# A change to a kernel

A Trainium2 kernel in Tile. Each change is traced through the code before it is run; then its result is given, and at the end why.

## The inputs

From the reference program:

~~~python
D_MODEL = 1024
BATCH = 1
SEQ = 256
DEPTH = 4
GRID_W = 64
CTX_LEN = 256
N_MIXERS = 3
ALPHA = (2 * DEPTH) ** 0.25
BETA = (8 * DEPTH) ** -0.25
LN_EPS = 1e-5
SCAN_BLOCK = 128
S5_GROUP = 16
S5_GROUPS = D_MODEL // S5_GROUP
S5_STATE = 64
ML_INNER = 2 * D_MODEL
ML_HEADS = 4
ML_HEAD_DIM = ML_INNER // ML_HEADS
ML_CONV = 3
CV_KERNEL = 31
FFN_HIDDEN = ((8 * D_MODEL // 3 + 255) // 256) * 256
FFN_CONV = 3
N_S5_LAYERS = (DEPTH + 2) // 3
N_ML_LAYERS = (DEPTH + 1) // 3
N_CV_LAYERS = DEPTH // 3
kernel_name = 'hybrid_s5_mlstm_conformer_prefix_trunk'
F32 = jnp.float32
~~~

The reference program's inputs, by name, type and shape:

~~~text
x: float32 [1, 256, 1024]
c: float32 [1, 1024]
ctx: float32 [1, 256, 1024]
c_ctx: float32 [1024]
mod_w: float32 [4, 1024, 6144]
mod_b: float32 [4, 6144]
post_ln_g: float32 [4, 2, 1024]
post_ln_b: float32 [4, 2, 1024]
ffn_w_gate: float32 [4, 1024, 2816]
ffn_w_up: float32 [4, 1024, 2816]
ffn_conv_w: float32 [4, 3, 3, 2816]
ffn_conv_b: float32 [4, 2816]
ffn_w_down: float32 [4, 2816, 1024]
s5_lambda_re: float32 [2, 2, 64, 64]
s5_lambda_im: float32 [2, 2, 64, 64]
s5_log_dt: float32 [2, 2, 64]
s5_b_re: float32 [2, 2, 64, 64, 16]
s5_b_im: float32 [2, 2, 64, 64, 16]
s5_c_re: float32 [2, 2, 64, 16, 64]
s5_c_im: float32 [2, 2, 64, 16, 64]
s5_d: float32 [2, 1024]
s5_w_glu: float32 [2, 1024, 2048]
s5_b_glu: float32 [2, 2048]
ml_w_up: float32 [1, 1024, 4096]
ml_conv_w: float32 [1, 3, 2048]
ml_conv_b: float32 [1, 2048]
ml_w_q: float32 [1, 2048, 2048]
ml_w_k: float32 [1, 2048, 2048]
ml_w_v: float32 [1, 2048, 2048]
ml_w_gates: float32 [1, 3, 2048, 16]
ml_b_gates: float32 [1, 16]
ml_gn_g: float32 [1, 2048]
ml_skip: float32 [1, 2048]
ml_w_down: float32 [1, 2048, 1024]
cv_w_in: float32 [1, 1024, 2048]
cv_b_in: float32 [1, 2048]
cv_dw_w: float32 [1, 31, 1024]
cv_dw_b: float32 [1, 1024]
cv_ln_g: float32 [1, 1024]
cv_ln_b: float32 [1, 1024]
cv_w_out: float32 [1, 1024, 1024]
cv_b_out: float32 [1, 1024]
~~~

## The kernel

This version passes the check below. Parts that the changes do not touch are left out, as marked.

~~~python
import math
from collections import deque
from contextlib import ExitStack
import numpy as np
import concourse.bass as bass
import concourse.tile as tile
from concourse import mybir
F32 = mybir.dt.float32
F32R = mybir.dt.float32r
AF = mybir.ActivationFunctionType
ALU = mybir.AluOpType
P = 128
D = 1024
DEPTH = 4
KD = D // P
FH = 2816
NF = FH // P
E = 2048
KE = E // P
NH = 4
HD = 512
G = 64
GS = 16
ALPHA = (2 * DEPTH) ** 0.25
EPS = 1e-5
NEG = -1e30
TWO_PI = 2.0 * math.pi
MAGIC = 12582912.0
C1 = 6.28125
C2 = float(np.float32(np.round((TWO_PI - C1) * 2.0 ** 21) / 2.0 ** 21))
C3 = float(np.float32(TWO_PI - C1 - C2))
CTX, LAT = 0, 1
NB = 64 * 64
NH16 = 6
WHL = 5
W32 = 5
NF5 = 8
NKEEP = 3
PE_TAPS = (0, -2, 2, -4, 4, -6, 6, -8, 8, -10, 10)
POOL_TAPS = (-15, 15, -14, 14, -13, 13, -12, 12)
def rd(ap):
    return ap.bitcast(F32)
def view(ap, dims, off=0):
    return bass.AP(tensor=ap.tensor, offset=ap.offset + off, ap=[list(ap.ap[0])] + [list(d) for d in dims])
class Trunk:
    def __init__(self, ctx, tc, A, out):
        self.tc, self.nc, self.A, self.out = tc, tc.nc, A, out
        ep = lambda **k: ctx.enter_context(tc.tile_pool(**k))
        self.cp = ep(name="cp", bufs=1)
        self.wp = ep(name="wp", bufs=4)
        self.zp = ep(name="zp", bufs=4)
        self.sp = ep(name="sp", bufs=2)
        self.hp = ep(name="hp", bufs=1)
        self.dp = ep(name="dp", bufs=1, space=bass.MemoryType.DRAM)
        self.pm = ep(name="pm", bufs=4, space=bass.MemoryType.PSUM)
        self.pa = ep(name="pa", bufs=4, space=bass.MemoryType.PSUM)
        nc = self.nc
        c = self.cp.tile([P, 560], F32, name="consts")
# ... lines 59 to 65 stand in the diff
        self.sgn = c[:, 552:553]
        self.dmask = c[0:8, 553:555]
        self.half = c[:, 555:556]
        self.lncol = self.cp.tile([P, 2 * DEPTH, 2, KD], F32, name="lncol")
        nc.sync.dma_start(self.lncol, A["lncol"])
        self.mods = {}
        cc = self.cp.tile([P, KD, 2], F32, name="ccin")
        nc.sync.dma_start(cc, A["cc"])
        self.cs = self.cp.tile([P, KD, 32], F32, name="cs")
        nc.vector.memset(self.cs, 0.0)
        nc.scalar.activation(self.cs[:, :, 0:2], cc, AF.Silu)
        self.fillers = deque()
        self.load = {"V": 0.0, "G": 0.0}
        self.lo_n = 0
        self.lo_pat = "V"
        self.last_w = None
        self.nxr = 3
        self.npe, self.early = (7, 7, 7, 7, 7, 7, 7, 11), ()
        self.nw, self.hold = 0, None
        self.hf, self.hm, self.hcv = (4, 4), (1, 2), (2, 4)
        self.last_mm = None
        self.final = False
        self.plan = (0, 0, 0, 0, 0, 0, 0, 0, 1, 0)
        self.norm_e = "AAAA"
        self.nkb = 4
        self.nrp, self.ngt, self.nr0, self.nr1, self.nr2 = 5, 5, 4, 0, (2, 2, 0, 0)
        self.nrq = 4
        self.nlate = 2
        self.nmid = 1
        self.pre = self.mm
        self.nf0, self.nf1, self.nf2, self.nf3 = 2, 16, 2, 2
    def fill(self, n=1):
        for _ in range(n):
            if self.fillers:
                self.fillers.popleft()()
    def drain(self):
        self.fill(len(self.fillers))
    def mm(self, name="mm"):
        return self.pm.tile([P, 512], F32, tag="mm", name=name)
    def acc(self, name="acc"):
        return self.pa.tile([P, 512], F32, tag="acc", name=name)
    def f5(self, name):
        return self.sp.tile([P, 512], F32, tag="f5", name=name, bufs=NF5)
    def slot(self, name, dt=F32):
        return self.hp.tile([P, 4096], dt, tag="h", name=name, bufs=NH16)
    def quarters(self, name, dt=F32R):
        st = {"n": 0}
        def get(_=None):
            i = st["n"] % 4
            if i == 0:
                st["t"] = self.slot(name, dt).rearrange("p (a n) -> p a n", a=4)
            st["n"] += 1
            q = st["t"][:, i]
            return q.rearrange("p (h n) -> p h n", h=2) if dt == F32R else q
        return get
    def zt(self, name):
        return self.zp.tile([P, D], F32, tag="z", name=name, bufs=4)
    def eng(self, n, rate_g=2.1, base_g=150.0, rate_v=1.04, base_v=70.0):
        v, g = self.load["V"] + n * rate_v + base_v, self.load["G"] + n * rate_g + base_g
        if v <= g:
            self.load["V"] = v
            return self.nc.vector
        self.load["G"] = g
        return self.nc.gpsimd
    def lo(self, out, src, hi, e=None):
        if e is None:
            e = self.lo_pat[self.lo_n % len(self.lo_pat)]
            self.lo_n += 1
        (self.nc.vector if e == "V" else self.nc.gpsimd).tensor_tensor(out=out, in0=src, in1=rd(hi), op=ALU.subtract)
    def split(self, src, hi, lo, e=None, he="A"):
        nc = self.nc
        if he == "A":
            nc.scalar.copy(hi, src)
        elif he == "V":
            nc.vector.tensor_copy(hi, src)
        else:
            nc.gpsimd.tensor_scalar(out=hi, in0=src, scalar1=1.0, scalar2=None, op0=ALU.mult)
        self.lo(lo, src, hi, e)
# ... lines 144 to 148 left out
    def wload(self, src):
        w = self.wraw(src)
        hl = self.wp.tile([P, 2, 1024], F32R, tag="whl", name="whl", bufs=WHL)
        self.nw += 1
        with ExitStack() as st:
            if self.hold and self.hold[0] < self.nw <= self.hold[1]:
                st.enter_context(self.tc.issue_after(self.hold[2]))
            self.split(w, hl[:, 0], hl[:, 1])
# ... lines 157 to 159 left out
    def mm3(self, ps, wh, wl, xh, xl, first, last):
        mm = self.nc.tensor.matmul
        mm(ps, wh, xh, start=first, stop=False)
        mm(ps, wh, xl, start=False, stop=False)
        self.last_mm = mm(ps, wl, xh, start=False, stop=last)
# ... lines 165 to 230 left out
    def mod_units(self, l, order=(1, 0, 2, 4, 3, 5), ring=("w32", W32), late=False):
# ... lines 232 to 236 left out
        def unit(v, k):
            if k == 0:
                mb = self.sp.tile([P, 256], F32, tag="mb", name="mb", bufs=1)
# ... lines 240 to 243 left out
            for q in range(4):
                nc.tensor.matmul(ps[32 * q:32 * q + 32, 0:256], self.cs[:, k, :], w[:, q * 256:(q + 1) * 256],
                                 start=(k == 0), stop=(k == KD - 1), skip_group_check=True)
        def finish(v):
            mb, ps = st.pop(v)
            col, grow = self.mods[l]
            r = self.sp.tile([P, 256], F32, tag="mrow", name=f"mrow{v}", bufs=1)
# ... lines 251 to 257 left out
            tp = self.mm(f"modt{v}")
            for hf in range(2):
                nc.tensor.transpose(tp[:, hf * P:(hf + 1) * P], r[:, hf * P:(hf + 1) * P], self.ident)
            nc.vector.tensor_copy(col[:, v].rearrange("p (q f) r -> p q f r", f=2), view(tp, [[32, 4], [128, 2], [1, 2]]))
# ... lines 262 to 266 left out
    def ucols(self, l, sub, fold):
        nc = self.nc
        col, _ = self.mods[l]
        v = 0 if sub == 0 else 3
        if fold is None:
            return col[:, v + 1], col[:, v]
        ab = self.cp.tile([P, 2, KD, 2], F32, tag="ucol", name=f"ucol{l}{sub}", bufs=2)
        g = self.lncol[:, fold, 0, :].unsqueeze(2).to_broadcast([P, KD, 2])
        b = self.lncol[:, fold, 1, :].unsqueeze(2).to_broadcast([P, KD, 2])
# ... lines 276 to 279 left out
    def ut_pair(self, part, n, cols, X):
# ... lines 281 to 284 left out
        for k in range(KD):
            tp = self.acc("ut")
            for i in range(2):
                nc.tensor.transpose(tp[:, i * P:(i + 1) * P], n[2 * part + i][:, k * P:(k + 1) * P], self.ident)
            u = self.sp.tile([P, 256], F32, tag="u2", name="u2", bufs=2)
            s1, s2 = sc[:, k, r:r + 1], sh[:, k, r:r + 1]
            hi = X[k][:, 0, a:a + 256]
            if k % 2 == 0:
                nc.scalar.activation(u, tp[:, 0:256], AF.Identity, scale=s1, bias=s2)
                nc.scalar.copy(hi, u)
            else:
                nc.vector.tensor_scalar(out=u, in0=tp[:, 0:256], scalar1=s1, scalar2=s2, op0=ALU.mult, op1=ALU.add)
                nc.scalar.activation(hi, tp[:, 0:256], AF.Identity, scale=s1, bias=s2)
            self.lo(X[k][:, 1, a:a + 256], u, hi, "V")
    def norm(self, dst, src, width, e="A"):
        nc = self.nc
        ns = (width + 511) // 512
        st = self.sp.tile([P, 2, 6], F32, tag="st", name="st", bufs=4)
        for i in range(ns):
            nc.vector.bn_stats(st[:, i, :], src[:, i * 512:(i + 1) * 512])
        mv = self.sp.tile([P, 4], F32, tag="mv", name="mv", bufs=4)
# ... lines 306 to 314 left out
    def rows(self, l, sub, tts):
        nc, A = self.nc, self.A
        blk = self.quarters("rows", F32)
        _, grow = self.mods[l]
# ... lines 319 to 329 left out
    def resid(self, R, z, hsrc, t, half, ps, first, bias=None):
# ... lines 331 to 339 left out
        if first:
# ... lines 341 to 345 left out
    def post(self, R, z, t, dst):
# ... lines 347 to 350 left out
        for half in range(2):
            hs = slice(half * 512, half * 512 + 512)
            hh = self.f5("hh")
            e.tensor_tensor(out=hh, in0=z[t][:, hs], in1=R["lng"][:, hs], op=ALU.mult)
            e.tensor_tensor(out=hh, in0=hh, in1=R["lnb"][:, hs], op=ALU.add)
            q.dma_start(dst(t)[:, hs], hh)
# ... lines 357 to 359 left out
    def ffn(self, l, X, tts, hsrc, hdst, pool, nxt, mid=None):
# ... lines 361 to 364 left out
        hact = self.quarters("hid")
        cw = self.sp.tile([P, NF, 10], F32, tag="cw", name="cw", bufs=1)
# ... lines 367 to 369 left out
        def gu(fs, stag=False):
            if stag and not lat:
# ... lines 372 to 376 left out
                for i, f in enumerate(fs):
# ... lines 378 to 385 left out
        def part(f0, f1, first, ts=tts, hook=None):
            def emit(t, half, ps):
                self.resid(R, z, hsrc, t, half, ps, first)
# ... lines 389 to 405 left out
        def hook(n):
            for _ in range(min(n, len(steps))):
# ... lines 408 to 419 left out
    def ffn_act(self, w, pg, pu, a0, hact):
        nc = self.nc
        g = self.f5("gate")
        nc.scalar.copy(g[:, a0:], pg[:, a0:])
# ... lines 424 to 442 left out
        self.split(c[:, a0:], x[:, 0, a0:], x[:, 1, a0:], e="G")
        return x
    def conformer(self, l, X, hsrc, hdst, pool, nxt):
        nc, A = self.nc, self.A
        V = nc.vector
        hact, dact, yact = self.quarters("hx"), self.quarters("dg"), self.quarters("cvy")
        cw = self.sp.tile([P, KD, 32], F32, tag="cw", name="cvw", bufs=1)
        nc.sync.dma_start(cw, A["cvdw"])
        cb = self.sp.tile([P, KD, 4], F32, tag="cb", name="cvb", bufs=1)
# ... lines 452 to 457 left out
        def diags(i):
            res = []
            for j, o in enumerate(PE_TAPS[:self.npe[i]]):
# ... lines 461 to 465 left out
                V.scalar_tensor_tensor(out=dg[:, 1], in0=self.ident, scalar=w, in1=rd(dg[:, 0]),
                                       op0=ALU.mult, op1=ALU.subtract)
                res.append((o, dg))
            return res
        def conv(i, pa, pg, dgs):
# ... lines 471 to 477 left out
            self.split(hm, hx[:, 0], hx[:, 1], e="V")
# ... lines 479 to 481 left out
            for j, (o, dg) in enumerate(dgs):
# ... lines 483 to 502 left out
            for j, o in enumerate(dve_taps[2:]):
# ... lines 504 to 515 left out
            outs = [(self.mm(n), [self.wload(A["cvin"][i0, j])]) for j, n in ((0, "pa"), (1, "pg"))]
            self.dense(outs, X, [(0, 256), (256, 512)] if i0 == 0 else [(0, 512)])
            cv.append(conv(i0, outs[0][0], outs[1][0], dgs))
            self.fill(pool["cf"])
        self.lo_pat = "V"
        z = {}
        for t in range(4):
            n = z[t] = self.zt("cvn")
            for hf in range(2):
                tp = self.mm("cvt")
                for kk in range(4):
                    nc.tensor.transpose(tp[:, kk * P:(kk + 1) * P], cv[hf * 4 + kk][:, t * P:(t + 1) * P], self.ident)
                nc.scalar.copy(n[:, hf * 512:(hf + 1) * 512], tp)
            self.norm(n, n, D, "VA"[t % 2])
            self.fill(pool["c1"][t])
        Y = []
        for k in range(KD):
            tp = self.mm("cvt2")
            for t in range(4):
                nc.tensor.transpose(tp[:, t * P:(t + 1) * P], z[t][:, k * P:(k + 1) * P], self.ident)
            u = self.f5("cvs")
            nc.scalar.activation(u, tp, AF.Silu, scale=cb[:, k, 2:3], bias=cb[:, k, 3:4])
            x = yact()
            self.split(u, x[:, 0], x[:, 1], e="V")
            Y.append(x)
            self.fill(pool["c2"][k])
        bo = self.quarters("bo", F32)()
        nc.sync.dma_start(bo, A["cv_b_out"][0:1].broadcast_to([P, D]))
        src = lambda half, k: A["cvout"][half, k:k + 2].rearrange("k p n -> p k n")
        return self.finish(l, Y, src, lambda k: A["cvout"][:, 4 + k].rearrange("h p n -> p h n"), hsrc, hdst, nxt, bo)
    def finish(self, l, Y, src, tsrc, hsrc, hdst, nxt, bias=None):
        R = self.rows(l, 0, range(4))
        z = {t: self.zt(f"z{t}") for t in range(4)}
        self.natural(Y[:-4], src, range(4), lambda t, half, ps: self.resid(R, z, hsrc, t, half, ps, True, bias))
        X = self.tail(Y[-4:], tsrc, range(4), lambda t, half, ps: self.resid(R, z, hsrc, t, half, ps, False),
                      (R, z, hdst, nxt))
        return X, z
    def mlstm(self, l, X, hsrc, hdst, pool, nxt):
        nc, A = self.nc, self.A
        V = nc.vector
        f5 = self.f5
        cact, qact, kact = self.quarters("xc"), self.quarters("q"), self.quarters("k")
        zt2 = lambda n: self.zt(n).rearrange("p (a n) -> p a n", a=2)
        mc = self.sp.tile([P, KE, 6], F32, tag="cw", name="mlcol", bufs=1)
        nc.sync.dma_start(mc, A["mlcol"])
        bg = self.sp.tile([8, 2], F32, tag="bg", name="bg", bufs=1)
        nc.sync.dma_start(bg, A["mlbg"])
        dt = lambda n, *s: self.dp.tile([*s, P, 512], F32, name=n)
        xs, bs, vs, ss = dt("xs", KE), dt("bs", KE), dt("vs", NH, 4), dt("ss", NH, 4)
        us = self.dp.tile([KD, P, 2, 512], F32, name="us")
        for k in range(KD):
            nc.sync.dma_start(us[k], rd(X[k]))
        hc = self.sp.tile([P, KE, 2], F32, tag="hc", name="hc", bufs=1)
        V.tensor_scalar(out=hc, in0=mc[:, :, 4:6], scalar1=0.5, scalar2=None, op0=ALU.mult)
        self.hold_w(*self.hm)
        xc = []
        s2 = lambda x: x.rearrange("p (s n) -> p s n", s=2)
        for i in range(KE):
            px = self.mm("px")
            self.dense([(px, [self.wload(A["mlup"][i, 0])])], X, [(0, 256), (256, 512)] if i == 0 else [(0, 512)])
            xm = f5("xm")
            nc.scalar.copy(xm, px)
            nc.sync.dma_start(xs[i], xm)
            c = f5("xcv")
            nc.scalar.activation(c, px, AF.Identity, scale=mc[:, i, 1:2], bias=mc[:, i, 3:4])
            c3, x3 = s2(c), s2(xm)
            V.scalar_tensor_tensor(out=c3[:, :, 1:], in0=x3[:, :, :-1], scalar=mc[:, i, 0:1], in1=c3[:, :, 1:],
                                   op0=ALU.mult, op1=ALU.add)
            V.scalar_tensor_tensor(out=c3[:, :, :-1], in0=x3[:, :, 1:], scalar=mc[:, i, 2:3], in1=c3[:, :, :-1],
                                   op0=ALU.mult, op1=ALU.add)
            nc.scalar.activation(c, c, AF.Silu)
            x = cact()
            self.split(c, x[:, 0], x[:, 1], e="G")
            xc.append(x)
            bb = f5("bb")
            nc.scalar.activation(bb, c, AF.Copy, scale=hc[:, i, 1:2])
            nc.scalar.dma_start(bs[i], bb)
            self.fill(pool["fill"])
# ... lines 594 to 608 stand in the diff
            sacc = None
            for which, name in ((0, "mlq"), (1, "mlk")):
                for ft in range(4):
                    e = hd * 4 + ft
                    if (hd, which, ft) == (NH - 1, 1, 3):
                        xr = [f5("xmr") for _ in range(self.nxr)]
                        with self.tc.issue_after(self.last_w.ins):
                            for i, v in enumerate(xr):
                                nc.sync.dma_start(v, xs[i])
                    ps = self.mm(name)
                    self.dense([(ps, [self.wload(A[name][e, j]) for j in range(2)])], xc, [(0, 512)])
                    x = (qact if which == 0 else kact)()
# ... lines 621 to 628 stand in the diff
                        if ft == 0:
                            sacc = [self.acc(f"S{t}") for t in range(4)]
                        for t in range(4):
                            ns = 256 if t < 2 else 512
                            ts = slice(t * P, (t + 1) * P)
                            self.mm3(sacc[t][:, :ns], q[ft][:, 0, ts], q[ft][:, 1, ts], x[:, 0, :ns], x[:, 1, :ns],
                                     ft == 0, ft == 3)
                    self.fill(pool["fill"])
            for t in range(4):
                ns = 256 if t < 2 else 512
                sv = f5("S")
                nc.scalar.copy(sv[:, :ns], sacc[t][:, :ns])
                nc.sync.dma_start(ss[hd, t, :, :ns], sv[:, :ns])
        self.drain()
        if pool.get("vfill"):
            self.fillers.extend(pool["vfill"]())
        xm = []
        mact = self.quarters("xm")
        for i in range(KE):
            if i < len(xr):
                v = xr[i]
            else:
                v = f5("xmr")
                nc.sync.dma_start(v, xs[i])
            x = mact()
            self.split(v, x[:, 0], x[:, 1], e="VG"[i % 2])
            xm.append(x)
        for hd in range(NH):
            accs = [self.acc("v") for _ in range(4)]
            for k0 in range(0, KE, 2):
                hl = self.wload(A["mlv"][hd, k0:k0 + 2].rearrange("k p n -> p k n"))
                for kk in range(2):
                    k = k0 + kk
                    for t in range(4):
                        ts = slice(t * P, (t + 1) * P)
                        self.mm3(accs[t], xm[k][:, 0, ts], xm[k][:, 1, ts], hl[:, 0, kk * 512:kk * 512 + 512],
                                 hl[:, 1, kk * 512:kk * 512 + 512], k == 0, k == KE - 1)
                self.fill(pool["vf"][(hd * KE + k0) // 2])
            vv = []
            for t in range(4):
                v = f5("v32")
                nc.scalar.copy(v, accs[t])
                nc.sync.dma_start(vs[hd, t], v)
                vv.append(v)
            for e4 in range(4):
# ... lines 674 to 682 stand in the diff
        X2 = []
        xact = self.quarters("X2")
        for k in range(KD):
            x = xact()
            nc.sync.dma_start(rd(x), us[k])
            X2.append(x)
        zst = {}
        zn = iter(range(KE))
        def zunit(n=1):
            for _ in range(n):
                e = next(zn, None)
                if e is None:
                    return
                if not zst:
                    zst["t"] = self.slot("zz").rearrange("p (a n) -> p a n", a=8)
                pz = self.mm("pz")
                self.dense([(pz, [self.wload(A["mlup"][e, 1])])], X2, [(0, 512)])
                th = f5("th")
                nc.scalar.activation(th, pz, AF.Tanh, scale=0.5)
                V.scalar_tensor_tensor(out=zst["t"][:, e % 8], in0=th, scalar=1.0, in1=pz, op0=ALU.add, op1=ALU.mult)
        r8s = self.quarters("r8", F32)
        r8b = deque()
        def r8(name):
            if not r8b:
                q = r8s()
# ... lines 708 to 720 stand in the diff
        a8 = self.sp.tile([8, 512], F32, tag="a8", name="a8", bufs=1)
        V.tensor_scalar(out=t1, in0=gf, scalar1=-1.0, scalar2=None, op0=ALU.mult)
        V.tensor_tensor(out=t1, in0=t1, in1=gf, op=ALU.min)
        nc.scalar.activation(t2, t1, AF.Exp)
        nc.scalar.activation(t2, t2, AF.Ln, bias=1.0)
        V.tensor_scalar(out=t1, in0=gf, scalar1=0.0, scalar2=None, op0=ALU.min)
        V.tensor_tensor(out=lf, in0=t1, in1=t2, op=ALU.subtract)
        V.memset(t1, 1.0)
        def scan(out, d0, d1, init, op0, op1, bwd):
            if not bwd:
                V.tensor_tensor_scan(out=out, data0=d0, data1=d1, initial=init, op0=op0, op1=op1)
                return
            for a, b in ((0, 256), (256, 512)):
                ini = init if a == 0 else out[:, 0:1]
                rv = lambda x: view(x, [[-1, 256]], off=b - 1)
                V.tensor_tensor_scan(out=rv(out), data0=rv(d0), data1=rv(d1), initial=ini, op0=op0, op1=op1)
        Fb, gb = r8("Fb"), r8("gb")
        def both(dst, tmpb, d0, d1, init, op0, op1):
            scan(dst, d0, d1, init, op0, op1, False)
            scan(tmpb, d0, d1, init, op0, op1, True)
            V.tensor_scalar(out=dst, in0=dst, scalar1=self.dmask[:, 0:1], scalar2=None, op0=ALU.mult)
            V.scalar_tensor_tensor(out=dst, in0=tmpb, scalar=self.dmask[:, 1:2], in1=dst, op0=ALU.mult, op1=ALU.add)
        both(Fc, Fb, t1, lf, 0.0, ALU.mult, ALU.add)
        V.tensor_tensor(out=a8, in0=gi, in1=Fc, op=ALU.subtract)
        both(g8, gb, t1, a8, 0.0, ALU.mult, ALU.max)
        V.tensor_tensor(out=m8, in0=Fc, in1=g8, op=ALU.add)
        nc.scalar.activation(m8, m8, AF.Exp, scale=-1.0)
        V.tensor_scalar(out=g8, in0=g8, scalar1=-1.0, scalar2=None, op0=ALU.mult)
        gm = self.cp.tile([P, 4, 2, 8], F32, name="gm")
        ps = self.mm("gmt")
        for t in range(4):
            for j, src in enumerate((g8, m8)):
                o = (t * 2 + j) * 8
                nc.tensor.transpose(ps[:, o:o + 8], src[:, t * P:(t + 1) * P], self.ident[0:8, 0:8])
        V.tensor_copy(gm.rearrange("p a b c -> p (a b c)"), ps[:, 0:64])
        Y = []
        yact = self.quarters("Y")
        def stage_a(hd):
            ab = []
            for d in range(2):
                ps = self.mm("abc")
                nc.tensor.matmul(ps, view(self.ident[0:8], [[0, P]], off=d * 4 + hd), a8, start=True, stop=True)
                fd = zt2("fd")
                full, diag = fd[:, 0], fd[:, 1]
                nc.scalar.copy(full, ps)
                nc.gpsimd.tensor_tensor(out=diag.rearrange("p (b n) -> p b n", b=4),
                                        in0=full.rearrange("p (b n) -> p b n", b=4),
                                        in1=self.tri[d].unsqueeze(1).to_broadcast([P, 4, P]), op=ALU.add)
                ab.append((full, diag))
            VV = []
            for s in range(4):
                v = f5("vr")
                nc.sync.dma_start(v, vs[hd, s])
                if s % 2 == 0:
                    v2 = self.wp.tile([P, 2, 1024], F32R, tag="whl", name="V", bufs=WHL)
                x = v2[:, :, (s % 2) * 512:(s % 2) * 512 + 512]
                self.split(v, x[:, 0], x[:, 1], e="G", he="A")
                VV.append(x)
            return ab, VV
        def stage_w(hd, t, ab):
            ns = 256 if t < 2 else 512
            sv = f5("Sr")
            nc.sync.dma_start(sv[:, :ns], ss[hd, t, :, :ns])
            den = self.sp.tile([P, 8], F32, tag="den", name="den", bufs=3)
            ws = []
            for d in range(2):
                full, diag = ab[d]
                w = f5(f"w{d}")
                bias = gm[:, t, 0, d * 4 + hd:d * 4 + hd + 1]
                if d == 0:
                    rng = [(0, t * P)] if t else []
                    lo, hi = 0, (t + 1) * P
                else:
                    rng = {0: [(128, 256)], 1: [], 2: [(0, 256), (384, 512)], 3: [(0, 256)]}[t]
                    lo, hi = {0: (0, 256), 1: (128, 256), 2: (0, 512), 3: (0, 512)}[t]
                    if t == 3:
                        nc.gpsimd.memset(w[:, 256:384], 0.0)
# ... lines 798 to 805 left out
            V.tensor_tensor(out=den[:, 2:4], in0=den[:, 2:4], in1=view(gm[:, t, 1, :], [[4, 2]], off=hd), op=ALU.max)
            V.reciprocal(den[:, 4:6], den[:, 2:4])
            (wf, _, fh), (wb, bl, bh) = ws
# ... lines 809 to 818 left out
        def stage_p(pt):
            PT = []
            pact = self.quarters("PT")
            for s in range(4):
                a = 0 if s < 2 else 256
                x = pact()
                self.split(pt[s][:, a:], x[:, 0, a:], x[:, 1, a:], e="V")
# ... lines 826 to 836 left out
        def stage_y(hd, hn):
            for e4 in range(4):
                e = hd * 4 + e4
                tp = self.mm("hnt")
                for t in range(4):
                    nc.tensor.transpose(tp[:, t * P:(t + 1) * P], hn[t][:, e4 * P:(e4 + 1) * P], self.ident)
                zb = zt2("zb")
                nc.sync.dma_start(zb[:, 1], bs[e])
                V.scalar_tensor_tensor(out=zb[:, 0], in0=tp, scalar=hc[:, e, 0:1], in1=zb[:, 1], op0=ALU.mult, op1=ALU.add)
                nc.gpsimd.tensor_tensor(out=zb[:, 0], in0=zb[:, 0], in1=zst["t"][:, e % 8], op=ALU.mult)
                x = yact()
                self.split(zb[:, 0], x[:, 0], x[:, 1], e="VG"[e4 % 2])
# ... lines 849 to 851 left out
        for hd in range(NH + 1):
            if hd < NH:
                ab, VV = stage_a(hd)
                pt = [self.acc(f"pt{s}") for s in range(4)]
            hn = []
            for t in range(4):
                if hd < NH:
                    pw = stage_w(hd, t, ab)
                if prev:
                    hn.append(stage_v(t, *prev))
                if hd < NH:
                    stage_t(t, pw, pt)
                self.fill(pool["at"])
                zunit(pool["zt"][hd][t])
            if hd < NH:
                PT = stage_p(pt)
            if prev:
                stage_y(hd - 1, hn)
            prev = (PT, VV) if hd < NH else None
        src = lambda half, k: A["mldn"][half, k:k + 2].rearrange("k p n -> p k n")
        return self.finish(l, Y, src, lambda k: A["mldn"][:, 12 + k].rearrange("h p n -> p h n"), hsrc, hdst, nxt)
    def s5_small(self, o, blk):
        nc, A = self.nc, self.A
        V = nc.vector
        S = [self.f5(f"s5s{i}").rearrange("p (a n) -> p a n", a=4) for i in range(3)]
        lre, dt, ang, mag = (S[0][:, i] for i in range(4))
        t1, t2, nr, rr = (S[1][:, i] for i in range(4))
        sn, cs_, lim, _ = (S[2][:, i] for i in range(4))
        crci = self.sp.tile([P, 2, 128], F32, tag="crci", name=f"crci{o}", bufs=1)
# ... lines 881 to 893 left out
        V.tensor_scalar(out=rr, in0=ang, scalar1=1.0 / TWO_PI, scalar2=MAGIC, op0=ALU.mult, op1=ALU.add)
        ts1(rr, rr, MAGIC, ALU.subtract)
        for cst in (C1, C2, C3):
            V.scalar_tensor_tensor(out=ang, in0=rr, scalar=-cst, in1=ang, op0=ALU.mult, op1=ALU.add)
        V.tensor_scalar(out=ang, in0=ang, scalar1=math.pi, scalar2=-math.pi, op0=ALU.min, op1=ALU.max)
# ... lines 899 to 901 left out
        V.tensor_scalar(out=cs_, in0=cs_, scalar1=-2.0, scalar2=1.0, op0=ALU.mult, op1=ALU.add)
        PW = [blk(f"pw{d}").rearrange("p (k r g) -> p k r g", k=8, r=2) for d in range(2)]
        for d in range(2):
# ... lines 905 to 914 left out
            tt(ci[:, ds], t1[:, ds], t2[:, ds], ALU.subtract)
# ... lines 916 to 922 left out
        for d in range(2):
            for base, n in ((1, 1), (2, 2), (4, 4)):
# ... lines 925 to 932 left out
                tt(dst[:, :, 0], w1, w2, ALU.subtract)
# ... lines 934 to 936 left out
        a8, a16 = (self.cp.tile([P, 2, 2, 2, 32], F32, tag=t, name=f"{t}_{o}", bufs=1) for t in ("s5a8", "s5a16"))
        for d in range(2):
# ... lines 939 to 942 left out
            tt(p16[:, 0], p16[:, 0], w[:, d, 128:192], ALU.subtract)
# ... lines 944 to 960 left out
    def s5_sign(self, qb, qc, cz, e):
# ... lines 962 to 976 left out
        for d in range(2):
            nc.scalar.copy(dst[d], src[d])
    def s5_params(self, S, b, qb, qc, cz):
        nc = self.nc
        V = nc.vector
# ... lines 982 to 988 left out
        for w, a, c, op in ((0, 0, 1, ALU.subtract), (1, 1, 0, ALU.add)):
# ... lines 990 to 993 left out
    def cmul(self, e, out, pw, ri_off, k0, st, b, X1, X2, n, j0, tmp):
# ... lines 995 to 1000 left out
        e.tensor_tensor(out=ov, in0=ov, in1=tv, op=ALU.subtract)
    def s5_binc(self, S, d, b, X, out, tmp, e):
# ... lines 1003 to 1006 left out
        if e is self.nc.gpsimd:
            self.nc.scalar.copy(ov, X[:, 0, d])
# ... lines 1009 to 1016 left out
    def s5_bt(self, Bp, bt):
        nc = self.nc
        for h in range(2):
            tp = self.pre("btp")
            for i in range(4):
                nc.tensor.transpose(tp[:, i * P:(i + 1) * P], Bp[:, h * 4 + i, :], self.ident)
            nc.scalar.copy(bt[:, h * 512:h * 512 + 512], tp)
    def s5_k(self, b, cz, Bp, dcol):
        nc = self.nc
        V = nc.vector
        kp = self.pre("khat")
        for d in range(2):
            for g2 in range(2):
                for i in range(4):
                    g = 2 * i + g2
                    nc.tensor.matmul(kp[32 * i:32 * i + 32, d * P:(d + 1) * P], cz[:, d, g, :], Bp[d][:, g, :],
                                     start=(g2 == 0), stop=(g2 == 1), skip_group_check=True)
        kc = self.f5("kc")
        nc.scalar.copy(kc[:, 0:128], kp[:, 0:128])
        nc.scalar.copy(kc[:, 128:240], kp[:, 144:256])
        V.scalar_tensor_tensor(out=kc[:, 112:128], in0=self.diag16, scalar=dcol[:, b:b + 1], in1=kc[:, 112:128],
                               op0=ALU.mult, op1=ALU.add)
        V.tensor_tensor(out=kc[:, 112:128], in0=kc[:, 112:128], in1=kp[:, 128:144], op=ALU.add)
        return kc
    def s5_m(self, kc, Mt):
        nc = self.nc
        Mt = Mt.rearrange("p (g n) -> p g n", g=8)
        for j4 in range(2):
            tp = self.mm("mtp")
            for jj in range(4):
                w0 = (7 - (j4 * 4 + jj)) * 16
                nc.tensor.transpose(tp[:, jj * P:(jj + 1) * P], kc[:, w0:w0 + 128], self.ident)
            nc.scalar.copy(view(Mt, [[16, 4], [128, 8], [1, 16]], off=j4 * 64),
                           tp.rearrange("p (j g s) -> p j g s", j=4, g=8))
        return Mt
    def s5_scol(self, cols):
        nc = self.nc
        res = []
        for v, cv in enumerate(cols):
# ... lines 1056 to 1077 left out
    def s5_inc(self, part, b, U, bt, ST):
        nc = self.nc
        ps = self.mm("inc")
        for gi in range(8):
            a, e, g2 = gi // 4, (gi % 4) // 2, gi % 2
            for d in range(2):
                q = 2 * d + e
                ov = view(ps[32 * q:32 * q + 32], [[128, 2], [1, 64]], off=a * 256 + g2 * 64)
                nc.tensor.matmul(ov, U[:, 8 * b + gi, :], bt[:, d, gi * P:gi * P + P], start=True, stop=True, skip_group_check=True)
        i1 = self.f5("i1")
        nc.scalar.copy(i1, ps)
        return lambda: self.s5_inct(part, b, i1, ST)
    def s5_inct(self, part, b, i1, ST):
# ... lines 1091 to 1099 left out
        for d, c0, dst, slot, n, step in moves:
            off = d * 2048 + slot * 64 if dst.shape[1] == 4096 else d * 64
            nc.scalar.copy(view(dst, [[32, 2], [1, 4], [64, n]], off=off + 4 * b),
                           view(p2, [[256, 2], [32, 4], [step, n]], off=d * 128 + c0))
    def s5_mu(self, part, b, U, Mt, Y0):
        nc = self.nc
        ps = self.acc("mu")
        for a in range(2):
            for q in range(4):
                nc.tensor.matmul(ps[32 * q:32 * q + 32, a * P:(a + 1) * P], U[:, 8 * b + 4 * a + q, :], Mt[:, 4 * a + q, :],
                                 start=True, stop=True, skip_group_check=True)
        nc.scalar.copy(Y0[:, 2 * b:2 * b + 2].rearrange("p a n -> p (a n)"), ps[:, 0:256])
# ... lines 1112 to 1114 left out
    def s5_step(self, e, src, i, dst, j, a, n=1, st=128, c0=0, w=32):
        y1, y2 = (self.sp.tile([P, n * 4 * w], F32, tag=t, name=t, bufs=2) if n == 1 else self.f5(t)[:, 0:n * 4 * w]
# ... lines 1117 to 1134 left out
        V = self.nc.vector
# ... lines 1136 to 1139 left out
        V = self.nc.vector
# ... lines 1141 to 1153 left out
    def s5_sa(self, ST, part, fast=False):
        nc = self.nc
        SA = self.slot("SA").rearrange("p (d n) -> p d n", d=2)
        for half in range(2):
            for d in range(2):
                hf = half ^ d
                for ri in range(2):
                    for g2 in range(2):
# ... lines 1162 to 1166 left out
                        else:
                            nc.scalar.copy(dst, src)
        return SA
    def s5_y(self, part, SA, Y0, dgt, Yx, colmajor, keep={}, nf=0):
        nc = self.nc
        for ab in range(2):
            yg = self.zt("yg").rearrange("p (j a s) -> p j a s", j=8, a=8)
            for h in range(2):
# ... lines 1175 to 1179 left out
                        g = self.wp.tile([P, 2, 1024], F32, tag="whl", name="gt", bufs=WHL)
# ... lines 1181 to 1184 left out
                nc.tensor.matmul(ps, self.ident, Y0[:, 2 * b0:2 * b0 + 4].rearrange("p a n -> p (a n)"),
                                 start=True, stop=False, skip_group_check=True)
                for a in range(4):
                    b, gi = b0 + a // 2, (a % 2) * 4
                    for d in range(2):
                        for q in range(4):
                            g = 8 * b + gi + q
                            lhs = view(SA[:, d], [[64, 32]], off=(g % 2) * 32 + g // 2)
                            nc.tensor.matmul(ps[32 * q:32 * q + 32, a * P:(a + 1) * P], lhs,
                                             gt[a // 2][:, d, (gi + q) * P:(gi + q + 1) * P],
                                             start=False, stop=(d == 1), skip_group_check=True)
                nc.scalar.activation(yg[:, :, 4 * h:4 * h + 4].rearrange("p j a s -> p a j s"),
                                     ps.rearrange("p (a j s) -> p a j s", a=4, j=8), AF.Gelu_apprx_tanh)
            for e in range(2):
                tp = self.mm("yt")
                for r in range(4):
                    nc.tensor.transpose(tp[:, r * P:(r + 1) * P], yg[:, e * 4 + r].rearrange("p a s -> p (a s)"), self.ident)
                src = view(tp, [[32, 4], [128, 4], [1, 32]])
# ... lines 1203 to 1206 left out
                self.split(src, view(Yx[ab], dims, off), view(Yx[ab], dims, off + 512), e="V")
    def glu(self, l, o, Yx):
        nc, A = self.nc, self.A
        V = nc.vector
        X = [Yx[k // 4][:, k % 4] for k in range(KD)]
        row = self.quarters("rows", F32)
        g, bias = row("g"), row("bias")
        R = dict(gl=g, gc=g, lng=row("lng"), lnb=row("lnb"))
        _, grow = self.mods[l]
# ... lines 1216 to 1266 left out
    def s5_dcol(self, o):
        dcol = self.sp.tile([P, KD], F32, tag="dcol", name="dcol", bufs=1)
        self.nc.sync.dma_start(dcol, self.A["s5d"][o])
        return dcol
    def s5_first(self, hsrc, hdst, nxt):
        nc, A, tc = self.nc, self.A, self.tc
        self.pre = self.acc
        V = nc.vector
# ... lines 1275 to 1281 left out
        S = self.s5_small(0, lambda n: pw.popleft())
# ... lines 1283 to 1295 left out
            bt = self.wp.tile([P, 2, 1024], F32, tag="whl", name="bt", bufs=WHL)
# ... lines 1297 to 1310 left out
                gk = keep[b] = self.wp.tile([P, 2, 1024], F32, tag="whl", name="gt", bufs=WHL)
# ... lines 1312 to 1315 left out
            v = self.wp.tile([P, 2048], F32, tag="whl", name="v", bufs=WHL).rearrange("p (g n) -> p g n", g=16)
# ... lines 1317 to 1325 left out
        for i, u in enumerate(self.mod_units(0, (1, 0), late=True)):
# ... lines 1327 to 1344 left out
            Mt = self.s5_m(kc, self.wp.tile([P, 1024], F32, tag="w32", name="Mt", bufs=W32))
# ... lines 1346 to 1360 left out
        for p_ in (CTX, LAT):
# ... lines 1362 to 1367 left out
            if p_ == LAT:
                gx = self.slot("gtx")
                cells = [Y0[:, CTX].rearrange("p a n -> p (a n)"), gx[:, 0:2048], gx[:, 2048:4096]]
                keep = {b: c.rearrange("p (d n) -> p d n", d=2) for b, c in enumerate(cells)}
# ... lines 1372 to 1388 left out
        for ps in range(4):
# ... lines 1390 to 1410 left out
        V, GP = self.nc.vector, self.nc.gpsimd
# ... lines 1412 to 1440 left out
    def s5_part(self, prep, part, z):
        nc, A = self.nc, self.A
        V = nc.vector
        if part == CTX:
            prep["ns"] = self.dp.tile([512, D], F32, name="ns")
            prep["U"] = self.slot("U").rearrange("p (a g c) -> p a g c", a=2, g=G)
            cy = self.sp.tile([P, 128], F32, tag="cy", name="cy", bufs=1)
# ... lines 1448 to 1454 left out
        ring = lambda n: self.wp.tile([P, 2048], F32, tag="whl", name=n, bufs=WHL)
# ... lines 1456 to 1458 left out
            bt = self.wp.tile([P, 2, 1024], F32, tag="whl", name="bt", bufs=WHL)
# ... lines 1460 to 1464 left out
        def start():
# ... lines 1466 to 1471 left out
            else:
                wv = self.slot("w")
                w, prep["v"] = wv[:, 0:2048].rearrange("p (j d) -> p j d", j=8), wv[:, 2048:4096]
# ... lines 1475 to 1480 left out
        def unit():
            v = (ring("v") if part == CTX else prep["v"]).rearrange("p (g n) -> p g n", g=16)
            dst, src = v.rearrange("p g (j s) -> p j g s", j=8), prep["w"].rearrange("p j (g s) -> p j g s", s=GS)
            if part == CTX:
                nc.scalar.copy(dst, src)
            else:
                nc.scalar.copy(dst[:, 0:4], src[:, 0:4])
# ... lines 1488 to 1503 left out
        def last():
# ... lines 1505 to 1512 left out
        steps = [start, unit] + [lambda b=b: inc(b) for b in range(8)] + [last]
# ... lines 1514 to 1517 left out
    def s5_last(self, prep, z, late, hsrc, hdst, nxt, rest=()):
# ... lines 1519 to 1525 left out
        for n, f in ((self.nmid, lat[1]), (len(steps), None)):
            with self.tc.issue_after(self.last_bt.ins):
                for _ in range(min(n, len(steps))):
# ... lines 1529 to 1554 left out
                gts[b] = self.wp.tile([P, 2, 1024], F32, tag="whl", name="gt", bufs=WHL)
# ... lines 1556 to 1567 left out
        for ps in range(4):
# ... lines 1569 to 1571 left out
    def next_x(self, cols):
        def begin():
            x = self.quarters("X")
            return [x() for k in range(KD)]
        return dict(begin=begin, pair=lambda part, z, X: self.ut_pair(part, z, cols(), X))
    def input_h(self):
        A = self.A
        return lambda t: A["ctx"][t * P:(t + 1) * P] if t < 2 else A["x"][(t - 2) * P:(t - 1) * P]
    def run(self):
        tc = self.tc
        lat = (2, 3)
        out = lambda t: self.out[(t - 2) * P:(t - 1) * P]
        hs = [self.input_h()] + [self.hdram(f"h{i}") for i in range(7)] + [out]
        prep = {}
        pool = dict(fill=2, cf=2, c1=(0, 0, 0, 4), c2=(0, 0, 0, 0, 0, 0, 0, 0), m3=38, vf=(2, 0, 0, 0, 0, 0, 0, 0) + (2, 2, 2, 2) * 6, z0=4, a1=3, at=2, zt=((0, 1, 0, 1), (0, 1, 0, 1), (1, 1, 1, 1), (1, 1, 1, 1), (0, 0, 0, 0)))
        pool["vfill"] = lambda: self.s5_prep_units(prep)
        pool["afill"] = lambda: self.mod_units(2)
        nx = lambda l, sub, fold: self.next_x(lambda: self.ucols(l, sub, fold))
        X, z = self.s5_first(hs[0], hs[1], nx(0, 1, 0))
        X, z = self.ffn(0, X, range(4), hs[1], hs[2], pool, nx(1, 0, 1))
        X, z = self.mlstm(1, X, hs[2], hs[3], pool, nx(1, 1, 2))
        X, z = self.ffn(1, X, range(4), hs[3], hs[4], pool, nx(2, 0, 3))
        m3 = self.mod_units(3, (1, 0, 2, 4, 3, 5))
        m3.insert(19, lambda: prep.update(scol=self.s5_scol(self.ucols(3, 0, 5))))
        self.fillers.extend(m3[:pool["m3"]])
        X, z = self.conformer(2, X, hs[4], hs[5], pool, nx(2, 1, 4))
        h6 = lambda t: hs[6](t) if t >= 2 else None
        late, z = self.ffn(2, X, range(4), hs[5], h6, pool, None, lambda z: self.s5_part(prep, CTX, z))
        X, z = self.s5_last(prep, z, late, hs[6], hs[7], nx(3, 1, 6), m3[pool["m3"]:])
        self.lo_pat = "VG"
        self.final = True
        self.ffn(3, X, lat, hs[7], hs[8], pool, None)
def layout(I):
    f = lambda n: np.asarray(I[n])
    c = np.ascontiguousarray
    R = {}
    R["x"], R["ctx"] = f("x")[0], f("ctx")[0]
    tok = np.stack([R["ctx"], R["x"]], 0).reshape(2, 32, 8, 4, 16, GS)
    R["v0"] = c(tok.transpose(0, 3, 1, 4, 2, 5).reshape(2, P, 16, P))
    R["cc"] = c(np.stack([f("c")[0], f("c_ctx")]).reshape(2, KD, P).transpose(2, 1, 0))
    R["modw"] = f("mod_w")
    mb = np.zeros((DEPTH, 6, 4, 32, 256), np.float32)
    mb[:, :, :, 0:2] = f("mod_b").reshape(DEPTH, 6, 4, 1, 256)
    R["modb"] = mb.reshape(DEPTH, 6, P, 256)
    R["post_ln_g"], R["post_ln_b"] = f("post_ln_g"), f("post_ln_b")
    R["lncol"] = c(np.stack([f("post_ln_g"), f("post_ln_b")], 2).reshape(2 * DEPTH, 2, KD, P).transpose(3, 0, 1, 2))
    gu = np.stack([f("ffn_w_gate"), f("ffn_w_up")], 1).reshape(DEPTH, 2, KD, P, NF, P)
    R["fgu"] = c(gu.transpose(0, 4, 1, 3, 2, 5).reshape(DEPTH, NF, 2, P, 1024))
    half = lambda w: w.reshape(*w.shape[:-2], w.shape[-2] // P, P, 2, 512)
    R["fdn"] = c(half(f("ffn_w_down")).transpose(0, 3, 1, 2, 4))
    fc = np.concatenate([f("ffn_conv_w").reshape(DEPTH, 9, FH), f("ffn_conv_b")[:, None]], 1)
    R["fconv"] = c(fc.reshape(DEPTH, 10, NF, P).transpose(0, 3, 2, 1))
    lam = np.stack([f("s5_lambda_re"), f("s5_lambda_im")], 1)
    R["s5lam"] = c(lam.transpose(0, 1, 4, 2, 3).reshape(2, 2, 64, 128))
    R["s5dt"] = c(f("s5_log_dt").reshape(2, 128))
    br, bi = (f(n).reshape(2, 2, 8, 8, 64, GS).transpose(0, 2, 4, 1, 3, 5) for n in ("s5_b_re", "s5_b_im"))
    cr, ci = (f(n).reshape(2, 2, 8, 8, GS, 64).transpose(0, 2, 5, 1, 3, 4) for n in ("s5_c_re", "s5_c_im"))
    top, bot = np.stack([br, bi, cr, ci], 3), np.stack([bi, br, ci, cr], 3)
    R["s5q"] = c(np.concatenate([top, bot], 2).reshape(2, 8, P, 1024))
    R["s5d"] = c(f("s5_d").reshape(2, KD, P).transpose(0, 2, 1))
    glu = f("s5_w_glu").reshape(2, 2, 8, 4, GS, 2, 2, 512).transpose(0, 6, 5, 1, 3, 2, 4, 7)
    R["glu"] = c(glu.reshape(2, 2, 2, KD, P, 512))
    R["glub"] = c(f("s5_b_glu").reshape(2, 2, 2, 512).transpose(0, 2, 1, 3)[:, :, ::-1].reshape(2, 2, 1, D))
    R["mlup"] = c(f("ml_w_up")[0].reshape(KD, P, 2, KE, P).transpose(3, 2, 1, 0, 4).reshape(KE, 2, P, 1024))
    col = np.concatenate([f("ml_conv_w")[0], f("ml_conv_b"), f("ml_gn_g"), f("ml_skip")], 0)
    R["mlcol"] = c(col.reshape(6, KE, P).transpose(2, 1, 0))
    for nm, s in (("mlq", "ml_w_q"), ("mlk", "ml_w_k")):
        R[nm] = c(f(s)[0].reshape(2, 8, P, KE, P).transpose(3, 0, 2, 1, 4).reshape(KE, 2, P, 1024))
    R["mlv"] = c(f("ml_w_v")[0].reshape(KE, P, NH, HD).transpose(2, 0, 1, 3))
    R["mldn"] = c(half(f("ml_w_down")[0]).transpose(2, 0, 1, 3))
    R["mlgate"] = c(f("ml_w_gates")[0].reshape(3, KE, P, 16).transpose(2, 0, 1, 3))
    R["mlbg"] = c(f("ml_b_gates")[0].reshape(2, 2, NH).transpose(0, 2, 1).reshape(8, 2))
    R["cvin"] = c(f("cv_w_in")[0].reshape(KD, P, 2, KD, P).transpose(3, 2, 1, 0, 4).reshape(KD, 2, P, 1024))
    cb = np.concatenate([f("cv_b_in")[0].reshape(2, D), f("cv_ln_g"), f("cv_ln_b")], 0)
    R["cvb"] = c(cb.reshape(4, KD, P).transpose(2, 1, 0))
    dw = np.concatenate([f("cv_dw_w")[0], f("cv_dw_b")], 0)
    R["cvdw"] = c(dw.reshape(32, KD, P).transpose(2, 1, 0))
    R["cvout"] = c(half(f("cv_w_out")[0]).transpose(2, 0, 1, 3))
    R["cv_b_out"] = f("cv_b_out")
    k = np.zeros((P, 560), np.float32)
    i = np.arange(P)
# ... lines 1653 to 1663 stand in the diff
    k[:, 552] = np.where(i < 64, 1.0, -1.0)
    k[0:4, 553] = 1.0
    k[4:8, 554] = 1.0
    k[:, 555] = -0.5
    R["consts"] = k
    return R
def kernel(**inputs):
    import concourse.bacc as bacc
    from concourse.bass_utils import run_bass_kernel_spmd
    arrays = {f"in_{n}": np.ascontiguousarray(a) for n, a in layout(inputs).items()}
    nc = bacc.Bacc("TRN2", target_bir_lowering=False, num_devices=1)
    A = {n[3:]: nc.dram_tensor(n, a.shape, mybir.dt.from_np(a.dtype), kind="ExternalInput").ap() for n, a in arrays.items()}
    out = nc.dram_tensor("out", (256, D), F32, kind="ExternalOutput").ap()
    with tile.TileContext(nc, schedule_with_timeline_sim=True) as tc:
        with ExitStack() as ctx:
            Trunk(ctx, tc, A, out).run()
    r = run_bass_kernel_spmd(nc, [arrays], core_ids=[0])
    return np.asarray(r.results[0]["out"]).reshape(1, 256, D)
~~~

## The check

Each version is built for the chip and then run in the instruction-level simulator with its race detector on. The run must end, and the outputs must be finite and agree with the reference within bounds. A version can fail by a data race, a semaphore race, a deadlock, NaN or inf, wrong values, a read of memory that it has not written, or a refusal by the build. The simulator fills memory that was never written with NaN and refuses most reads of bytes that still belong to an earlier tile. Tile gives a tile its slot at its first write; tiles of one tag take their slots in the order in which the code first writes them, while other ready work may be reordered; a deadlock over slots is found when the kernel is built.

## Change 1, to the kernel above

~~~diff
--- before.py
+++ after.py
@@ -59,7 +59,7 @@
         nc.sync.dma_start(c, A["consts"])
         self.ident = c[:, 0:128]
         self.tri = (c[:, 128:256], c[:, 256:384])
-        self.foldi, self.foldf = c[:, 384:392], c[:, 392:400]
+        self.foldi, self.foldf = c[0:32, 384:392], c[0:32, 392:400]
         self.diag16 = c[:, 400:416]
         self.gmask = c[:, 416:424]
         self.rep = c[:, 424:552]
@@ -594,15 +594,17 @@
         wg = self.zt("wg")[:, 0:3 * KE * 16].rearrange("p (w e n) -> p w e n", w=3, e=KE)
         with self.tc.issue_after(self.last_w.ins):
             nc.sync.dma_start(wg, A["mlgate"])
-        wr = self.zp.tile([P, 2, 2, KE, 16], F32R, tag="z", name="wr", bufs=4)
-        self.split(wg[:, 0:2], wr[:, 0], wr[:, 1], e="V")
+        wr = self.zp.tile([P, 2, KE, 2, 16], F32R, tag="z", name="wr", bufs=4)
+        wv = self.zp.tile([P, KE, 2, 16], F32R, tag="z", name="wv", bufs=4)
+        self.split(wg[:, 0:2], wr[:, :, :, 0], wr[:, :, :, 1], e="V")
+        self.split(wg[:, 2], wv[:, :, 0], wv[:, :, 1], e="V")
         gp = self.mm("gates")
-        first = [True] * 4
-        def gates(q, pairs, last):
-            for j, (w, r) in enumerate(pairs):
-                nc.tensor.matmul(gp[32 * q:32 * q + 16, :], w, r, start=first[q],
-                                 stop=last and j == len(pairs) - 1, skip_group_check=True)
-                first[q] = False
+        ng = iter(range(3 * KE))
+        def gates(w, x):
+            n = next(ng)
+            for j in range(2):
+                nc.tensor.matmul(gp[0:32, :], w.rearrange("p h n -> p (h n)"), x[j],
+                                 start=n == j == 0, stop=n == 3 * KE - 1 and j == 1)
         scale = HD ** -0.5
         for hd in range(NH):
             q = []
@@ -621,8 +623,7 @@
                     s = 1.0 if which == 0 else scale
                     nc.scalar.activation(x[:, 0], ps, AF.Copy, scale=s)
                     V.scalar_tensor_tensor(out=x[:, 1], in0=ps, scalar=s, in1=rd(x[:, 0]), op0=ALU.mult, op1=ALU.subtract)
-                    wh, wl = wr[:, 0, which, e], wr[:, 1, which, e]
-                    gates(0, [(wh, x[:, 0]), (wl, x[:, 0]), (wh, x[:, 1])], False)
+                    gates(wr[:, which, e], (x[:, 0], x[:, 1]))
                     if which == 0:
                         q.append(x)
                     else:
@@ -674,9 +675,10 @@
                 tp = self.acc("vt")
                 for t in range(4):
                     nc.tensor.transpose(tp[:, t * P:(t + 1) * P], vv[t][:, e4 * P:(e4 + 1) * P], self.ident)
-                vt = f5("vt")
-                V.tensor_copy(vt, tp)
-                gates(e4, [(wg[:, 2, hd * 4 + e4, :], vt)], hd == NH - 1)
+                vt = [self.sp.tile([P, 512], F32R, tag="f5", name="vt", bufs=NF5) for _ in range(2)]
+                nc.scalar.copy(vt[0], tp)
+                V.tensor_tensor(out=vt[1], in0=tp, in1=rd(vt[0]), op=ALU.subtract)
+                gates(wv[:, hd * 4 + e4], vt)
         self.drain()
         if pool.get("afill"):
             self.fillers.extend(pool["afill"]())
@@ -708,13 +710,11 @@
                 r8b.extend([q[0:8, 0:512], q[0:8, 512:1024]])
             return r8b.popleft()
         gsb = f5("gsb")
-        nc.gpsimd.memset(gsb, 0.0)
-        for q in range(4):
-            nc.scalar.copy(gsb[32 * q:32 * q + 16], gp[32 * q:32 * q + 16])
+        V.tensor_copy(gsb[0:32], gp[0:32])
         gi, gf = r8("gi"), r8("gf")
         for fold, dst, j in ((self.foldi, gi, 0), (self.foldf, gf, 1)):
             ps = self.mm("gfold")
-            nc.tensor.matmul(ps[0:8, :], fold, gsb, start=True, stop=True)
+            nc.tensor.matmul(ps[0:8, :], fold, gsb[0:32], start=True, stop=True)
             V.tensor_scalar(out=dst, in0=ps[0:8, :], scalar1=bg[:, j:j + 1], scalar2=None, op0=ALU.add)
         zunit(pool["z0"])
         t1, t2, lf, Fc, g8, m8 = (r8(f"r{i}") for i in range(6))
@@ -1653,11 +1653,11 @@
     k[:, 0:128] = np.eye(P)
     k[:, 128:256] = np.where(i[None, :] <= i[:, None], 0.0, NEG)
     k[:, 256:384] = np.where(i[None, :] >= i[:, None], 0.0, NEG)
-    for q in range(4):
+    for q in range(2):
         for d in range(2):
             for hh in range(4):
-                k[32 * q + d * 8 + hh, 384 + d * 4 + hh] = 1.0
-                k[32 * q + d * 8 + 4 + hh, 392 + d * 4 + hh] = 1.0
+                k[16 * q + d * 8 + hh, 384 + d * 4 + hh] = 1.0
+                k[16 * q + d * 8 + 4 + hh, 392 + d * 4 + hh] = 1.0
     k[:, 400:416] = (i[:, None] % 16 == np.arange(16)[None, :])
     k[:, 416:424] = (i[:, None] // 16 == np.arange(8)[None, :])
     k[:, 424:552] = (i[:, None] % 16 == i[None, :] % 16)
~~~

### Trace

1. The diff, in order.
 - `foldi`, `foldf`: the same const columns 384:400, now only partitions 0:32.
 - `wr` becomes `[P, 2, KE, 2, 16]`. A new `wv [P, KE, 2, 16]` joins tag `z` (4 slots). Two splits read `wg`.
 - `gates(w, x)` counts its calls and writes `gp[0:32]`, one group, no `skip_group_check`.
 - q/k call: `wr[:, which, e]` with the two halves of `x`.
 - v part: `vt` becomes two F32R tiles of tag `f5` (8 slots), written by ScalarE and VectorE.
 - `gsb`: memset and four copies become one VectorE copy of 32 partitions. The fold matmul contracts over 32.
 - `layout`: the fold rows become `16 * q + ...`, q in 0, 1.

2. Fold slices. `c` is filled whole by the DMA of `A["consts"]`, 560 columns on 128 partitions, so `c[0:32, 384:392]` has data. The only printed user of `foldi` and `foldf` is the fold loop. Lhs and rhs both start at partition 0 with 32 partitions, and the output is `ps[0:8, :]`. The operands agree.

3. Weight shapes. `wg` holds 3·16·16 = 768 columns. `wg[:, 0:2]` is [128, 2, 16, 16], and `wr[:, :, :, 0]` is [128, 2, 16, 16] with steps 512, 32, 1. The other half starts 16 elements later. The two splits fill all 2·16·2·16 = 1024 elements of `wr`. `wg[:, 2]` is [128, 16, 16] and `wv[:, :, 0]` has that shape; its two halves fill all 512 elements. ScalarE writes the F32R high part, then VectorE reads `wg` and `rd(hi)` and writes the low part. Both engines may touch SBUF, and Tile orders the read after the write.

4. Does the third `z` tile jam the four slots? `wg`, `wr` and `wv` are live together for a moment. A `wg` byte is last read by the splits, where before it lived until the last v gate. Through q/k the holders are `wr` and `wv`, two, as `wg` and `wr` were. Through v only `wv` remains, in place of `wg`. The incoming four residual tiles of `ffn(0)` have readers that do not depend on the gate weights. After v, `fd` and `zb` find `wv` releasable at its last matmul. The slot size stays at 4 KiB, since `wv` needs 2 KiB. The printed lines show no holder that waits for `wv`.

5. Matmul operands. `wr[:, which, e]` is [128, 2, 16] with steps 16 and 1, so `"p h n -> p (h n)"` gives 32 contiguous columns: 0:16 high, 16:32 low. The moving operand is `x[:, 0]` or `x[:, 1]`, [128, 512] F32R, so the output is [32, 512], 2 KiB per partition, exactly one bank. Both operands are F32R, and all their writers produce F32R outputs: `split`, `activation`, `scalar_tensor_tensor`. The output starts at partition 0, column tile 0.

6. Flags and the counter. `start=n == j == 0` chains: n equals j and j equals 0, so true only for call 0, j 0. Call 0 is head 0, q, ft 0. Calls per head in q/k: 2·4 = 8, so 32 over four heads (n = 0 to 31). The v part gives 4·4 = 16 (n = 32 to 47). `3 * KE` is 48, so `next(ng)` never runs out and `stop` falls on n = 47, j = 1, head 3, e4 3. A middle trip, n = 32 (head 0, e4 0 of v), has start false and adds. In total 96 matmuls write the same region.

7. Is the accumulation correct on the bits? The Trainium skill's PSUM page says `first_mm` clears the bits over the bank on each 32-partition quadrant written, and later matmuls add where they are set. The output is exactly quadrant 0. The first matmul writes all 32 partitions and 512 columns, so nothing stale is added. `gp` keeps one `mm` slot alone; other open groups such as `sacc` lie in other banks. `mm3` already interleaves four open groups without `skip_group_check`, each in its own bank, so one group in one bank brings no new form of group. All writes hit the same bytes, so their order is kept.

8. Arithmetic. Rows 0:16 get wh·(xh + xl) and rows 16:32 get wl·(xh + xl). The former three terms lacked wl·xl; the new sum has it. For v, the former exact F32 product becomes (wh + wl)·(vh + vl). The low parts carry the rounding residue, which is as fine as the products the rest of the kernel uses. k stays scaled by `scale` on both halves, as its former gate product was.

9. `vt`. ScalarE reads PSUM `tp` into `vt[0]`, F32R. VectorE then reads `tp` and `rd(vt[0])` and writes `vt[1]`. Do the two engines read the same bank together? The second needs `vt[0]`, so it starts after the first completes. VectorE has one PSUM input and one SBUF input, within the limit of one PSUM tensor. `rd` is applied to a whole tile; `view(tp, ...)` takes `.tensor`, `.offset` and `.ap` from such a tile, so it behaves as an access pattern. `gates(wv[:, hd * 4 + e4], vt)` indexes the list at 0 and 1, both fully written.

10. `f5` slots. In the e4 loop `vv` holds 4 of 8 until e4 = 3, which leaves 4. Each trip takes 2: trip 0 uses two, trip 1 two more, trip 2 waits for trip 0's matmuls. Those depend only on `wv`, `vt` and the order in `gp`, none of which needs a later `f5`. The `xmr` tiles were consumed by the splits into `xm` before this loop. No `fill` stands inside the e4 loop, so a filler matters only if it keeps `f5` tiles across units. It would take three kept tiles to exhaust 4 + 2 + 3 = 9. The body of `s5_prep_units` is left out, so no such holder can be shown. The tiles stay 2 KiB each, and F32 and F32R sharing a tag already occurs for tag `h`.

11. `gsb`. The copy reads `gp[0:32]` after n = 47 and writes 32 partitions on VectorE. With the memset gone, rows 32:128 are unwritten. Does anything read them? The fold matmul takes `gsb[0:32]`, and no other printed line uses `gsb`. The removed GpSimd and ScalarE writes leave no reader behind, and the next reader depends on the new copy through the tile.

12. Fold constants. Column 384 + d·4 + hh has ones at rows d·8 + hh and 16 + d·8 + hh. The first row is the high product of input-gate column d·8 + hh, the second its low product. For d = 1, hh = 3: rows 11 and 27. The forget columns add 4: rows 15 and 31, the last row in the slice. So the fold sums high and low for all eight (d, head) pairs, and `bg` is added as before.

13. Weighing. The riskiest new accesses are the second `vt` tile in the `f5` ring and the narrowed `gsb`. The first closes on 4 + 2 ≤ 8 with releases that need nothing later, the second on the `gsb[0:32]` slice in the matmul. The count of 48 closes the flags. The remaining doubt is a filler in left-out lines that keeps `f5` or `z` tiles. The forecast is a pass.

Verdict before the run: it passes the check (chance of passing: 88 in 100).

### Result

The version passed the check.

## Why change 1 passed

A near version deadlocked:

~~~text
DeadlockException: Deadlock detected!
Tile mb_12232 (needed by I-12233, InstDMACopy from kernel.py::240) is waiting for a slot of tag 'mb' (without tag= or offset=, a tile's tag is its name) of pool 'sp' (bufs=1); all of that tag's slots are held by mb_12028.
Tile cvw_17250 (needed by I-17251, InstDMACopy from kernel.py::450) is waiting for a slot of tag 'cw' of pool 'sp' (bufs=1); all of that tag's slots are held by cw_14408.
Tile vt_10795 (needed by I-10796, InstTensorCopy from kernel.py::679) is waiting for a slot of tag 'h' of pool 'hp' (bufs=6); all of that tag's slots are held by pA_9938, pB_9939, xm_9843, xm_9856, xm_9873, xm_9890.
[cut]
~~~

From that version to this one:

~~~diff
--- before.py
+++ after.py
@@ -604,5 +604,5 @@
             n = next(ng)
             for j in range(2):
-                nc.tensor.matmul(gp[0:32, :], w.rearrange("p h n -> p (h n)"), x[:, j],
+                nc.tensor.matmul(gp[0:32, :], w.rearrange("p h n -> p (h n)"), x[j],
                                  start=n == j == 0, stop=n == 3 * KE - 1 and j == 1)
         scale = HD ** -0.5
@@ -624,5 +624,5 @@
                     nc.scalar.activation(x[:, 0], ps, AF.Copy, scale=s)
                     V.scalar_tensor_tensor(out=x[:, 1], in0=ps, scalar=s, in1=rd(x[:, 0]), op0=ALU.mult, op1=ALU.subtract)
-                    gates(wr[:, which, e], x)
+                    gates(wr[:, which, e], (x[:, 0], x[:, 1]))
                     if which == 0:
                         q.append(x)
@@ -645,5 +645,5 @@
             self.fillers.extend(pool["vfill"]())
         xm = []
-        mact, vact = self.quarters("xm"), self.quarters("vt")
+        mact = self.quarters("xm")
         for i in range(KE):
             if i < len(xr):
@@ -676,7 +676,7 @@
                 for t in range(4):
                     nc.tensor.transpose(tp[:, t * P:(t + 1) * P], vv[t][:, e4 * P:(e4 + 1) * P], self.ident)
-                vt = vact()
-                nc.scalar.copy(vt[:, 0], tp)
-                V.tensor_tensor(out=vt[:, 1], in0=tp, in1=rd(vt[:, 0]), op=ALU.subtract)
+                vt = [self.sp.tile([P, 512], F32R, tag="f5", name="vt", bufs=NF5) for _ in range(2)]
+                nc.scalar.copy(vt[0], tp)
+                V.tensor_tensor(out=vt[1], in0=tp, in1=rd(vt[0]), op=ALU.subtract)
                 gates(wv[:, hd * 4 + e4], vt)
         self.drain()
~~~

The rounded V halves could most easily have broken in choosing their ring. The version allocates them with `self.sp.tile([P, 512], F32R, tag="f5", name="vt", bufs=NF5)`. By the printed lines `vv` holds 4 of 8 slots and each `e4` trip adds 2, which its own two gate matmuls release.

The near version took `vact = self.quarters("vt")`, tag `h`, `NH16 = 6`. Its message lists the holders: four `xm` tiles (16 quarters, 4 per slot) plus `pA` and `pB`, which come from code not printed. That is 6 of 6, and `vt` would be a seventh. `xm[k]` is read by `mm3` in every head, so it stays live until head 3, while a `vt` is needed in each head. Likely the loop closes through PSUM: four `tp` tiles awaiting their copies hold all 4 `acc` slots, so the next head's `accs` cannot start. The waits on `mb` and `cw` are likely downstream.

The deciding rule, a tag's slot count against its live tiles, is in the code and the message. The counter `3 * KE` = 48 calls and the 32-row fold also hold: nothing printed reads `gsb` beyond `gsb[0:32]`.

On a chip. No chip run of this version is shown, and a pass in the simulator leaves that open.

The trace in hindsight. The forecast was right. Step 10 decided it: 4 slots for `vv` and 2 per trip out of 8, released by matmuls that need no later `f5` tile. Recounted, 4 + 2 + 3 = 9 against 8 is correct, as are 48 calls, 96 matmuls and rows 11, 27, 15 and 31. Step 3 is false in one phrase: a single split, with its high and low writes, fills `wr`, and the second split fills `wv`. Steps 10 and 13 left open whether a filler in left-out lines keeps `f5` or `z` tiles; the pass shows that none starves those rings in the build or the simulator, not that none keeps a tile. Step 10 named prep fillers as possible holders; the near message shows `pA` and `pB` holding tag `h`, a ring the change does not use for `vt`.

To carry over. When a change adds or enlarges a per-trip tile inside a long loop, count the tag's slots against the tiles that live until the loop's last trip, including those kept by background units, and check that the new tile's readers need no later slot.
